# A change to a kernel

A Trainium2 kernel in raw Bass. Each change is traced through the code before it is run; then its result is given, and at the end why.

## The inputs

From the reference program:

~~~python
D_MODEL = 1024
BATCH = 1
SEQ = 256
DEPTH = 2
HEAD_DIM = 64
A_HEADS = 8
A_KV_RANK = 128
IDX_HEADS = 4
IDX_DIM = 64
IDX_TOPK_MAX = 256
B_HEADS = 8
C_HEADS = 16
MOBA_BLOCK = 256
MOBA_TOPK = 3
Q_BLOCK = 128
D_FF = -(-8 * D_MODEL // (3 * 256)) * 256
DEEPNORM_ALPHA = (2 * DEPTH) ** 0.25
DEEPNORM_BETA = (8 * DEPTH) ** -0.25
EVEN_IN = A_HEADS * HEAD_DIM + A_KV_RANK + IDX_HEADS * IDX_DIM + IDX_DIM + IDX_HEADS + 3 * B_HEADS * HEAD_DIM
ODD_IN = 3 * C_HEADS * HEAD_DIM
NEG = -1e30
kernel_name = "hybrid_dsa_stickbreak_moba_deepnorm"
_drawn_inputs = setup_inputs
def setup_inputs(seed: int = 0) -> dict:
    key = jax.random.key(seed)
    ks = jax.random.split(key, 16)
    n_even = (DEPTH + 1) // 2
    n_odd = DEPTH // 2
    f32 = jnp.float32
    nrm = lambda k, shp, s: jax.random.normal(k, shp, f32) * s
    return {
        "x": jax.random.normal(ks[0], (BATCH, SEQ, D_MODEL), f32),
        "even_w_in": nrm(ks[1], (n_even, D_MODEL, EVEN_IN), D_MODEL ** -0.5),
        "even_kv_norm": 1.0 + nrm(ks[2], (n_even, A_KV_RANK), 0.05),
        "even_w_uk": nrm(ks[3], (n_even, A_HEADS, HEAD_DIM, A_KV_RANK), A_KV_RANK ** -0.5),
        "even_w_uv": nrm(ks[4], (n_even, A_HEADS, A_KV_RANK, HEAD_DIM), A_KV_RANK ** -0.5),
        "even_w_out": nrm(ks[5], (n_even, D_MODEL, D_MODEL), D_MODEL ** -0.5 * DEEPNORM_BETA),
        "odd_w_in": nrm(ks[6], (n_odd, D_MODEL, ODD_IN), D_MODEL ** -0.5),
        "odd_w_out": nrm(ks[7], (n_odd, D_MODEL, D_MODEL), D_MODEL ** -0.5 * DEEPNORM_BETA),
        "ln_mix_g": 1.0 + nrm(ks[8], (DEPTH, D_MODEL), 0.05),
        "ln_mix_b": nrm(ks[9], (DEPTH, D_MODEL), 0.02),
        "ffn_gate": nrm(ks[10], (DEPTH, D_MODEL, D_FF), D_MODEL ** -0.5),
        "ffn_up": nrm(ks[11], (DEPTH, D_MODEL, D_FF), D_MODEL ** -0.5),
        "ffn_down": nrm(ks[12], (DEPTH, D_FF, D_MODEL), D_FF ** -0.5 * DEEPNORM_BETA),
        "ln_ffn_g": 1.0 + nrm(ks[13], (DEPTH, D_MODEL), 0.05),
        "ln_ffn_b": nrm(ks[14], (DEPTH, D_MODEL), 0.02),
    }
def setup_inputs(seed=0):
    import zlib
    import numpy as np
    out = dict(_drawn_inputs(seed))
    spreads = {}
    factors = {'even_kv_norm': 8.0}
    for name, (base, spread) in spreads.items():
        noise = np.random.default_rng([zlib.crc32(name.encode()), seed]).standard_normal(out[name].shape)
        drawn = base * np.exp(spread * noise) if base else spread * noise
        out[name] = __import__('jax').numpy.asarray(drawn.astype(out[name].dtype))
    for name, factor in factors.items():
        out[name] = (out[name] * factor).astype(out[name].dtype)
    return out
~~~

## The kernel

This version passes the check below. Parts that the changes do not touch are left out, as marked.

~~~python
from contextlib import ExitStack
import concourse.bass as bass
from concourse import mybir
F32 = mybir.dt.float32
F32R = mybir.dt.float32r
ALU = mybir.AluOpType
ACT = mybir.ActivationFunctionType
AX_X = mybir.AxisListType.X
P = 128
D = 1024
S = 256
KT = D // P
DH = 64
A_HEADS, B_HEADS, C_HEADS, I_HEADS = 8, 8, 16, 4
# ... lines 15 to 23 left out
RING, RAW = 6, 2
# ... lines 25 to 28 left out
L1_WHAT = (("v", 1), ("v", 0), ("q", 0), ("k", 0), ("q", 1), ("k", 1), ("q", 2), ("k", 2), ("v", 2), ("q", 3), ("k", 3),
# ... lines 30 to 33 left out
CHUNKS = L1_FFN + 3 * PAIRS
NORM_CHUNK = (L0_OUT + 3, L1_IN - 1, L1_OUT + 3, CHUNKS - 1)
# ... lines 36 to 39 left out
def build(nc, x, xT, stream, w_uk, w_uv, kv_norm, ln_rows, consts, out):
    with ExitStack() as ctx:
# ... lines 42 to 51 left out
        oThi = sb("oThi", [P, KT, S], F32R)
        oTlo = sb("oTlo", [P, KT, S], F32R)
        ahi, alo = oThi, oTlo
        qT = sb("qT", [P, KT, S])
        kT = sb("kT", [P, KT, S])
        v = sb("v", [P, 2, D])
# ... lines 58 to 65 left out
        small = sb("small", [P, 192])
# ... lines 67 to 70 left out
        bank = [ctx.enter_context(nc.psum_tensor(f"bank{b}", [P, 512], F32)) for b in range(8)]
# ... lines 72 to 82 left out
        first = kT[:].rearrange("p k s -> p (k s)")
        FIRST = [slice(i * CW // 2, (i + 1) * CW // 2) for i in range(2)]
        QUARTER = [slice(i * CW // 4, (i + 1) * CW // 4) for i in range(4)]
        craw = bank[7][:, 0:S].rearrange("p (t c) -> p t c", t=2)
        sgate = scratch[:, 0:2, 0:S]
        aful = scratch[:, 2:4, 0:S]
        gful, uful = kT[:, 0:2, :], kT[:, 2:4, :]
        idx = scratch[:, 4, :]
        wq_i = small[:, 64:72].rearrange("p (t i) -> p t i", t=2)
        m8 = small[:, 72:88].rearrange("p (t e) -> p t e", t=2)
# ... lines 93 to 99 stand in the diff
        msq = small[:, 160:162]
        eps = small[:, 162:164]
        raw_loaded = [[sem(f"raw_loaded{i}{j}") for j in range(2)] for i in range(RAW)]
        xT_loaded = [sem(f"xT_loaded{i}") for i in range(2)]
        first_loaded = [sem(f"first_loaded{i}") for i in range(2)]
        first_hi, first_lo = sem("first_hi"), sem("first_lo")
        dist_loaded = sem("dist_loaded")
        x_loaded, par_loaded, rows_loaded = sem("x_loaded"), sem("par_loaded"), sem("rows_loaded")
        whi_ready, wlo_ready, chunk_used = sem("whi_ready"), sem("wlo_ready"), sem("chunk_used")
        hThi_ready, hTlo_ready = sem("hThi_ready"), sem("hTlo_ready")
        proj_evac = sem("proj_evac")
# ... lines 111 to 121 left out
        scores_done, logits_done, max_done, probs_ready = (
            sem("scores_done"), sem("logits_done"), sem("max_done"), sem("probs_ready"))
        probT_done, probT_ready, pv_done = sem("probT_done"), sem("probT_ready"), sem("pv_done")
        rinv_ready, pnorm_ready, oThi_ready, oTlo_ready = (
            sem("rinv_ready"), sem("pnorm_ready"), sem("oThi_ready"), sem("oTlo_ready"))
# ... lines 127 to 129 left out
        acc_done, res_done, stat_done, mv_ready, lnv_ready, rstd_ready, norm_ready = (
            sem("acc_done"), sem("res_done"), sem("stat_done"), sem("mv_ready"), sem("lnv_ready"),
# ... lines 132 to 138 left out
        block = ctx.enter_context(nc.Block())
        SLOTS0 = 18
        FILL0 = [(4 + s // 2, s % 2) for s in range(12)] + [(10, 0), (11, 0), (10, 1), (11, 1), (12, 0), (12, 1)]
        Z_AT, R_AT, BV_AT = {0: 0, 5: 1, 8: 2, 11: 3}, {2: 0, 7: 1, 10: 2, 13: 3}, {5: 0, 10: 1, 12: 2, 15: 3}
        S_AT, T_AT, AV_AT = {5: 0, 8: 1, 11: 2, 13: 3}, {8: 0, 11: 1, 13: 2, 15: 3}, {10: 0, 12: 1, 15: 2, 16: 3}
        EARLY = (0, 5, 11)
# ... lines 145 to 154 stand in the diff
            for kind, at in (("B", BV_AT), ("A", AV_AT)):
                if s in at:
                    PV[kind, at[s]] = len(PV)
        for j in range(C_PAIRS):
            PV["C", j] = len(PV)
        SOFT_PV = [PV["A", j] for j in range(A_PAIRS)] + [PV["C", j] for j in range(C_PAIRS)]
# ... lines 161 to 164 left out
        def o_place(kind, j):
            if kind == "C":
                return bank[3], j % 2, j
            if kind == "A":
                return (bank[6], 0, j) if j < 2 else (bank[3], j - 2, j)
            return bank[1 if j == 3 else 6], 1, 4 + j
# ... lines 171 to 179 stand in the diff
            return bank[t][:].rearrange("p (j g f) -> p j g f", j=2, g=2)
        def tile_bank(t):
            return 2 * ((t + 1) % 2)
        @block.sync
        def _(sp):
            half = (slice(0, HW), slice(HW, CW))
            sp.dma_start(first[:, FIRST[0]], stream[0][:, FIRST[0]]).then_inc(first_loaded[0], 16)
            for j in range(2):
                sp.dma_start(hT[:, 4 * j:4 * j + 4], xT[:, 4 * j:4 * j + 4]).then_inc(xT_loaded[j], 16)
            sp.dma_start(first[:, FIRST[1]], stream[0][:, FIRST[1]]).then_inc(first_loaded[1], 16)
# ... lines 190 to 195 left out
            def pairs_of_chunks(first, end):
                with sp.Fori(first // RAW, end // RAW) as i:
# ... lines 198 to 203 left out
            for c in range(L1_IN - 1, L1_OUT + 1):
                for j in range(2):
                    sp.wait_ge(wlo_ready, 2 * (c - RAW) + j - 1)
                    at = L1_IN + L1_ORDER[c - L1_IN] if L1_IN <= c < L1_OUT else c
                    sp.dma_start(raw[:, c % RAW, half[j]], stream[at][:, half[j]]).then_inc(raw_loaded[c % RAW][j], 16)
            pairs_of_chunks(L1_OUT + 1, CHUNKS)
            for t in range(2):
                for a in range(2):
                    cols = slice(a * 512, (a + 1) * 512)
# ... lines 213 to 216 left out
        def _(pool):
# ... lines 218 to 244 left out
            for n in range(4):
                if n % 2 == 0:
                    if n == 0:
                        pool.wait_ge(z_done, B_HEADS)
                    pool.wait_ge(scores_done, A_HEADS if n == 0 else A_HEADS + C_HEADS)
# ... lines 250 to 253 left out
                if n < 3:
                    for b in range(4):
                        part = (slice(None), slice(2 * b, 2 * b + 2), slice(0, P))
                        pool.wait_ge(hT0_ready, 4 * n + b + 1)
                        nc.gpsimd.tensor_tensor(hTlo[part], hT[part], hThi[part].bitcast(F32), ALU.subtract
                                                ).then_inc(hTlo0_ready, 1)
        @block.scalar
        def _(act):
            def split_hi_half(c, j, i=0):
                act.wait_ge(raw_loaded[c % RAW][j], 16 * (c // RAW + c % RAW) + 16 * (RING // RAW) * i)
                nc.scalar.copy(whi[:, c % RING, j * HW:(j + 1) * HW], raw[:, c % RAW, j * HW:(j + 1) * HW]
                               ).then_inc(whi_ready, 1)
            def split_hi(c, i=0):
                if c >= RING or not isinstance(i, int):
                    act.wait_ge(chunk_used, c - RING + 1 + RING * i)
                for j in range(2):
                    split_hi_half(c, j, i)
            def evac_proj(c, n, dst, scale=1.0):
                act.wait_ge(chunk_used, c + 1)
                nc.scalar.activation(dst, bank[4 + n % 2][:].rearrange("p (t c) -> p t c", t=2), ACT.Copy,
                                     scale=scale).then_inc(proj_evac, 1)
            def exp_rows(n):
                act.wait_ge(max_done, 2 * n + 2)
                p = prob[:, n % 4]
                if n >= 4:
                    act.wait_ge(rinv_ready, n // 2 - 1)
                nc.scalar.activation(p[:, 0:P], p[:, 0:P], ACT.Exp, bias=nmax[:, n % 4, 0:1],
                                     accum_out=rsum[:, n % 4, 0:1])
                nc.scalar.activation(p[:, P:TRI], p[:, P:TRI], ACT.Exp, bias=nmax[:, n % 4, 1:2],
                                     accum_out=rsum[:, n % 4, 1:2]).then_inc(probs_ready, 1)
            def evac_probT(n):
                act.wait_ge(probT_done, n + 1)
                if n >= 4:
                    act.wait_ge(pv_done, SOFT_PV[(n - 4) // 2] + 1)
                nc.scalar.copy(probT[:, n % 4], probT_bank(n)[:, 0:TRI]).then_inc(probT_ready, 1)
            def evac_oT_hi(kind, j):
                o, half, kt = o_place(kind, j)
                act.wait_ge(pv_done, PV[kind, j] + 1)
                nc.scalar.copy(oThi[:, kt, :], o[:, half * S:(half + 1) * S]).then_inc(oThi_ready, 1)
# ... lines 293 to 298 stand in the diff
                act.wait_ge(mv_ready, k + 1)
                nc.scalar.activation(lnv[:, t:t + 1], mv[:, t, 1:2], ACT.Ln, bias=eps[:, 0:1]).then_inc(lnv_ready, 1)
                act.wait_ge(lnv_ready, k + 1)
                nc.scalar.activation(rstd[:, t:t + 1], lnv[:, t:t + 1], ACT.Exp, scale=-0.5).then_inc(rstd_ready, 1)
            def norm(n):
                norm_rstd(n, 0)
                if n == 1:
                    split_hi(NORM_CHUNK[n] + AHEAD - 1)
                for b in range(4):
                    part = (slice(None), slice(2 * b, 2 * b + 2), slice(0, P))
                    turned = turned_pair(n, 0, b)
                    act.wait_ge(tr0_done, 2 * n + b // 2 + 1)
                    nc.scalar.copy(hThi[part], turned).then_inc(hThi0_ready, 1)
                    nc.scalar.copy(hT[part], turned).then_inc(hT0_ready, 1)
                norm_rstd(n, 1)
                split_hi(NORM_CHUNK[n] + AHEAD)
                for b in range(4):
                    act.wait_ge(tr1_done, 2 * n + b // 2 + 1)
                    nc.scalar.copy(hThi[:, 2 * b:2 * b + 2, P:S], turned_pair(n, 1, b)).then_inc(hThi_ready, 1)
            act.preload_act_table_set("natural_log_exp_and_others")
            def first_quarter(i):
                act.wait_ge(first_loaded[i // 2], 16)
                nc.scalar.copy(whi[:, 0, QUARTER[i]], first[:, QUARTER[i]]).then_inc(first_hi, 1)
            first_quarter(0)
            first_quarter(1)
            for b in range(4):
                act.wait_ge(xT_loaded[b // 2], 16)
                nc.scalar.copy(hThi[:, 2 * b:2 * b + 2], hT[:, 2 * b:2 * b + 2]).then_inc(hThi_ready, 1)
# ... lines 327 to 330 left out
            act.wait_ge(chunk_used, 1)
            nc.scalar.copy(crawT, bank[4][:, S:2 * S])
            nc.scalar.copy(wT, bank[4][DH:DH + I_HEADS, 0:S])
            nc.scalar.copy(kiT[0:DH], bank[4][0:DH, 0:S])
            nc.scalar.copy(kiT[DH:P], bank[4][0:DH, 0:S]).then_inc(proj_evac, 1)
# ... lines 336 to 359 left out
            nc.scalar.copy(ukT, bank[6][:]).then_inc(ukT_ready, 1)
            act.wait_ge(ctr_done, 1)
            nc.scalar.copy(cT, bank[7][:, S:2 * S]).then_inc(cT_ready, 1)
# ... lines 363 to 377 left out
            def fill_split_hi(c, half):
                if half == 0:
                    act.wait_ge(chunk_used, c - RING + 1)
# ... lines 381 to 394 left out
            def stick_exp(m):
                for n in (2 * m, 2 * m + 1):
                    act.wait_ge(rem_done, n + 1)
                    if n >= 2:
                        act.wait_ge(pv_done, PV["B", m - 1] + 1)
# ... lines 400 to 433 left out
            def ffn_rows(L, base):
                for t in range(2):
                    if t == 0:
                        act.wait_ge(rows_done, 2 * L + 1)
                    else:
                        act.wait_ge(chunk_used, base + 2)
# ... lines 440 to 444 left out
                for t in range(2):
# ... lines 446 to 448 left out
                    nc.scalar.copy(ahi[:, t, :], bank[4 + t][:, 0:S]).then_inc(ahi_ready, 1)
            def ffn_tile(L, c, t, i=0, more=1, ahi_first=False):
# ... lines 451 to 453 left out
                nc.scalar.copy(gful[:, t % 2], bank[tile_bank(t)][:, S:2 * S]).then_inc(glo_ready, 1)
# ... lines 455 to 459 left out
                act.wait_ge(chunk_used, c + 1 + RING * i)
                nc.scalar.copy(uful[:, t % 2], bank[tile_bank(t) + 1][:, S:2 * S]).then_inc(ulo_ready, 1)
                act.wait_ge(amul_ready, n + 1)
                nc.scalar.copy(ahi[:, FF_SLOT[t], :], aful[:, t % 2]).then_inc(ahi_ready, 1)
                if more and ahi_first:
                    split_hi(c + AHEAD, i)
            def ffn(L):
# ... lines 467 to 476 left out
                c = base + 4 + RING * LOOPS
                for at in range(3):
                    more = c + at + AHEAD < CHUNKS
                    if at < 2:
                        ffn_tile(L, c + at, 4 + 4 * LOOPS + at, 0, more, at == 1)
                    elif more:
                        split_hi(c + at + AHEAD)
            split_hi(NORM_CHUNK[0] + AHEAD - 1)
# ... lines 485 to 489 left out
            def evac_l1(q):
                what, g = L1_WHAT[q]
                dst = {"q": qT[:, 2 * g:2 * g + 2, :], "k": kT[:, 2 * g:2 * g + 2, :], "v": v[:, :, g * S:(g + 1) * S]}
                if q == 2:
                    act.wait_ge(norm_ready, 8)
                evac_proj(L1_IN + q, 10 + q, dst[what], DH ** -0.5 if what == "q" else 1.0)
            for q in range(4):
                split_hi(L1_IN + q + AHEAD)
                if q < 2:
                    if q == 0:
                        act.wait_ge(rows_done, 2)
                    else:
                        act.wait_ge(chunk_used, L1_IN + 2)
                    nc.scalar.copy(v[:, q, 0:2 * S], bank[4 + q][:]).then_inc(proj_evac, 1)
                else:
                    evac_l1(q)
            for s in range(SLOTS1):
                q, half = FILL1[s]
# ... lines 508 to 522 stand in the diff
            act.preload_act_table_set("natural_log_exp_and_others")
            norm_rstd(3, 0)
            norm_rstd(3, 1)
        @block.vector
        def _(dve):
            def split_lo_half(c, j, i=0):
                cols = slice(j * HW, (j + 1) * HW)
                dve.wait_ge(whi_ready, 2 * c + j - 1 + 2 * RING * i)
                nc.vector.tensor_tensor(wlo[:, c % RING, cols], raw[:, c % RAW, cols],
                                        whi[:, c % RING, cols].bitcast(F32), ALU.subtract).then_inc(wlo_ready, 1)
# ... lines 533 to 535 left out
            def logits(n, slope, table):
# ... lines 537 to 540 left out
                nc.vector.scalar_tensor_tensor(out=p, in0=table, scalar=float(slope), in1=score_bank(n)[:, 0:TRI],
                                               op0=ALU.mult, op1=ALU.add).then_inc(logits_done, 1)
                dve.wait_ge(logits_done, n + 1)
# ... lines 544 to 547 left out
            def normalise(j):
                b = slice(2 * (j % 2), 2 * (j % 2) + 2)
                dve.wait_ge(probs_ready, 2 * j + 2)
                if j >= 2:
                    dve.wait_ge(pnorm_ready, 2 * j - 2)
                nc.vector.reciprocal(rinv[:, b], rsum[:, b]).then_inc(rinv_ready, 1)
                dve.wait_ge(rinv_ready, j + 1)
                for n in (2 * j, 2 * j + 1):
                    p = prob[:, n % 4]
                    nc.vector.tensor_scalar(p[:, 0:P], p[:, 0:P], rinv[:, n % 4, 0:1], None, ALU.mult)
                    nc.vector.tensor_scalar(p[:, P:TRI], p[:, P:TRI], rinv[:, n % 4, 1:2], None, ALU.mult
                                            ).then_inc(pnorm_ready, 1)
            def evac_oT_lo(kind, j):
                o, half, kt = o_place(kind, j)
                dve.wait_ge(oThi_ready, PV[kind, j] + 1)
                nc.vector.tensor_tensor(oTlo[:, kt, :], o[:, half * S:(half + 1) * S], oThi[:, kt, :].bitcast(F32),
                                        ALU.subtract).then_inc(oTlo_ready, 1)
            def evac_both_lo(s):
# ... lines 566 to 571 stand in the diff
                    dve.wait_ge(x_loaded, 16)
                for t in range(2):
# ... lines 574 to 591 stand in the diff
                        cols = slice(a * 512, (a + 1) * 512)
                        nc.vector.scalar_tensor_tensor(out=h[:, t, cols], in0=h[:, t, cols], scalar=mv[:, t, 0:1],
                                                       in1=grow[:, cols], op0=ALU.subtract, op1=ALU.mult
                                                       ).then_inc(scaled, 1)
                    dve.wait_ge(rstd_ready, k + 1)
                    for a in range(2):
                        cols = slice(a * 512, (a + 1) * 512)
                        dve.wait_ge(scaled, 2 * k + a + 1)
                        nc.vector.scalar_tensor_tensor(out=h[:, t, cols], in0=h[:, t, cols],
                                                       scalar=rstd[:, t:t + 1], in1=brow[:, cols], op0=ALU.mult,
                                                       op1=ALU.add).then_inc(norm_ready, 1)
                if n == 1:
                    split_lo_half(NORM_CHUNK[n] + AHEAD - 1, 1)
                if last:
                    return
                for b in range(4):
                    part = (slice(None), slice(2 * b, 2 * b + 2), slice(P, S))
                    dve.wait_ge(hThi_ready, 4 * (n + 1) + 2 * (b // 2) + 2)
                    nc.vector.tensor_tensor(hTlo[part], turned_pair(n, 1, b), hThi[part].bitcast(F32), ALU.subtract
                                            ).then_inc(hTlo_ready, 1)
                split_lo(NORM_CHUNK[n] + AHEAD)
            def first_quarter(i):
                dve.wait_ge(first_hi, i + 1)
                nc.vector.tensor_tensor(wlo[:, 0, QUARTER[i]], first[:, QUARTER[i]],
                                        whi[:, 0, QUARTER[i]].bitcast(F32), ALU.subtract).then_inc(first_lo, 1)
            first_quarter(0)
            for b in range(4):
                dve.wait_ge(hThi_ready, b + 1)
                nc.vector.tensor_tensor(hTlo[:, 2 * b:2 * b + 2], hT[:, 2 * b:2 * b + 2],
                                        hThi[:, 2 * b:2 * b + 2].bitcast(F32), ALU.subtract).then_inc(hTlo_ready, 1)
# ... lines 622 to 628 left out
            cols = (slice(0, P), slice(P, TRI))
# ... lines 630 to 667 left out
            def select():
# ... lines 669 to 672 left out
                nc.vector.tensor_tensor(dsel[:], dsel[:], dcaus, ALU.add).then_inc(dsel_ready, 1)
# ... lines 674 to 708 left out
            def ffn_rows(L, base):
# ... lines 710 to 717 left out
                for t in range(2):
# ... lines 719 to 721 left out
                    nc.vector.tensor_tensor(alo[:, t, :], bank[4 + t][:, 0:S], ahi[:, t, :].bitcast(F32),
                                            ALU.subtract).then_inc(alo_ready, 1)
            def ffn_tile(L, c, t, i=0, more=1, alo_first=False):
# ... lines 725 to 727 left out
                nc.vector.tensor_tensor(gful[:, t % 2], bank[tile_bank(t)][:, 0:S], gful[:, t % 2], ALU.add
# ... lines 729 to 732 left out
                nc.vector.tensor_tensor(uful[:, t % 2], bank[tile_bank(t) + 1][:, 0:S], uful[:, t % 2], ALU.add
# ... lines 734 to 740 left out
                nc.vector.tensor_tensor(alo[:, FF_SLOT[t], :], aful[:, t % 2], ahi[:, FF_SLOT[t], :].bitcast(F32),
                                        ALU.subtract).then_inc(alo_ready, 1)
                if more and alo_first:
                    split_lo(c + AHEAD, i)
            def ffn(L):
# ... lines 746 to 755 left out
                c = base + 4 + RING * LOOPS
                for at in range(3):
                    more = c + at + AHEAD < CHUNKS
                    if at < 2:
                        ffn_tile(L, c + at, 4 + 4 * LOOPS + at, 0, more, at == 1)
                    elif more:
                        split_lo(c + at + AHEAD)
            split_lo(NORM_CHUNK[0] + AHEAD - 1)
            norm(0)
            ffn(0)
            norm(1)
            for q in range(4):
# ... lines 768 to 779 stand in the diff
            ffn(1)
            norm(3)
        @block.tensor
        def _(pe):
            mm = nc.tensor.matmul
            HT_PASSES = ((whi, hThi), (whi, hTlo), (wlo, hThi))
            AT_PASSES = ((whi, ahi), (whi, alo), (wlo, ahi))
            def chunk(c, i=0):
                pe.wait_ge(wlo_ready, 2 * c + 2 * RING * i)
            def cols_out(dst, slot, off, first=False):
                for k in range(KT):
                    if first and k % 2 == 0:
                        pe.wait_ge(hTlo_ready, k // 2 + 1)
                    for j, (w, a) in enumerate(HT_PASSES):
                        last = mm(dst, w[:, slot, off + k * P:off + (k + 1) * P], a[:, k, :],
                                  start=(k == 0 and j == 0), stop=(k == KT - 1 and j == 2))
                return last
            def halves_out(dst, slot, off):
                for k in range(KT):
                    mm(dst[:], whi[:, slot, off + k * P:off + (k + 1) * P],
                       hTs[:, k].rearrange("p j s -> p (j s)"), start=(k == 0), stop=False)
                for k in range(KT):
                    last = mm(dst[:, 0:S], wlo[:, slot, off + k * P:off + (k + 1) * P], hThi[:, k, :],
                              start=False, stop=(k == KT - 1))
                return last
            def rows_out(dst, slot, t, n=0):
                def products(k, hi):
                    for j, (w, a) in enumerate(HT_PASSES):
                        if (a is hThi) == hi:
                            last = mm(dst, a[:, k, t * P:(t + 1) * P], w[:, slot, k * S:(k + 1) * S],
# ... lines 810 to 825 left out
            def rows_wide(n, t, slots, dst):
# ... lines 827 to 829 left out
                for k in range(KT):
                    cols = slice(k * S, (k + 1) * S)
                    if k % 2 == 0:
                        pe.wait_ge(hi_ready, base + k // 2 + 1)
                    mm(dst, hThi[:, k, toks], whi[:, slots, cols], start=(k == 0), stop=False)
                    mm(dst, hThi[:, k, toks], wlo[:, slots, cols], start=False, stop=False)
                for k in range(KT):
                    if k % 2 == 0:
                        pe.wait_ge(lo_ready, base + k // 2 + 1)
                    last = mm(dst, hTlo[:, k, toks], whi[:, slots, k * S:(k + 1) * S], start=False, stop=(k == KT - 1))
                return last
            def proj_quarter(c, n, half, part, is_v):
                if half == 0 and part == 0:
                    chunk(c)
                    if n >= 2:
                        pe.wait_ge(proj_evac, n - 1)
                dst = bank[4 + n % 2][:, half * S:(half + 1) * S]
                for k in range(part * 4, part * 4 + 4):
                    for j, (w, a) in enumerate(HT_PASSES):
                        if is_v:
                            at, by = a[:, k, half * P:(half + 1) * P], w[:, c % RING, k * S:(k + 1) * S]
                        else:
                            at, by = w[:, c % RING, (half * KT + k) * P:(half * KT + k + 1) * P], a[:, k, :]
                        last = mm(dst, at, by, start=(k == 0 and j == 0), stop=(k == KT - 1 and j == 2))
                if half == 1 and part == 1:
                    last.then_inc(chunk_used, 1)
            def proj_half(c, n, half, is_v):
                if half == 0:
                    chunk(c)
                    if n >= 2:
                        pe.wait_ge(proj_evac, n - 1)
                dst = bank[4 + n % 2][:, half * S:(half + 1) * S]
                if is_v:
                    last = rows_out(dst, c % RING, half)
                else:
                    last = cols_out(dst, c % RING, half * KT * P)
                if half == 1:
                    last.then_inc(chunk_used, 1)
            def out_part(c, kts, t, a, start=False, stop=False):
                for j in range(2):
                    for q, (w, o) in enumerate(AT_PASSES):
                        last = mm(bank[4 + 2 * t + a][:], o[:, kts[j], t * P:(t + 1) * P],
                                  w[:, c % RING, j * D + a * 512:j * D + (a + 1) * 512],
# ... lines 873 to 878 stand in the diff
                        last = out_part(c, kts, t, a, start)
                last.then_inc(chunk_used, 1)
            def last_out(parts, n, rest=None):
                for c, kts, alos in parts:
                    chunk(c)
                    if alos:
                        pe.wait_ge(alo_ready, alos)
                    end = c == parts[-1][0]
                    for a in range(2):
                        last = out_part(c, kts, 0, a, stop=end)
# ... lines 889 to 894 stand in the diff
                        last = out_part(c, kts, 1, a, stop=(c == parts[-1][0]))
                        if a == 1:
                            last.then_inc(chunk_used, 1)
                    if a == 0:
                        last.then_inc(acc_done, 1)
# ... lines 900 to 906 stand in the diff
                        pe.wait_ge(a_exp, B_HEADS)
                elif n < A_HEADS - 2:
                    pe.wait_ge(oTlo_ready, n)
                for b in range(3):
                    last = nc.tensor.transpose(probT_bank(n)[:, b * P:(b + 1) * P], prob[:, n % 4, b * P:(b + 1) * P],
                                               ident)
                last.then_inc(probT_done, 1)
            def score_pair(j, q_at, k_at):
                for t in range(2):
                    for e in range(2):
                        rows = slice(DH * e, DH * e + DH)
                        last = mm(score_bank(2 * j + e)[:, t * P:t * P + (t + 1) * P],
                                  qT[rows, q_at, t * P:(t + 1) * P], kT[rows, k_at, 0:(t + 1) * P],
                                  start=True, stop=True)
                        if t == 1:
                            last.then_inc(scores_done, 1)
            def value_pair(kind, j, v_at, a):
                o, half, _ = o_place(kind, j)
                for e in range(2):
                    rows = o[DH * e:DH * e + DH, half * S:(half + 1) * S]
                    mm(rows, v[:, 0, v_at + e * DH:v_at + (e + 1) * DH], a[e][:, 0:S], start=True, stop=False)
                for e in range(2):
                    rows = o[DH * e:DH * e + DH, half * S:(half + 1) * S]
                    last = mm(rows[:, P:S], v[:, 1, v_at + e * DH:v_at + (e + 1) * DH], a[e][:, S:TRI],
                              start=False, stop=True)
                last.then_inc(pv_done, 1)
            def dots(j):
                for t in range(2):
                    for e in range(2):
                        p = DH * e
                        last = mm(bank[2 * j + e][:, t * P:t * P + (t + 1) * P], qiT[p:p + DH, j, t * P:(t + 1) * P],
# ... lines 938 to 941 left out
            for j in range(WARM):
                mm(bank[j % 4][:], zeros[:, 0:P], zeros[:], start=True, stop=True)
            for tile in range(2):
                for b in range(KT // 2):
                    for j, (w, a) in enumerate(((whi, hThi), (wlo, hThi), (whi, hTlo))):
# ... lines 947 to 957 left out
            last.then_inc(chunk_used, 1)
# ... lines 959 to 961 left out
            cols_out(bank[5][:, S:2 * S], 1, KT * P).then_inc(chunk_used, 1)
# ... lines 963 to 971 left out
            pe.wait_ge(proj_evac, 2)
# ... lines 973 to 997 left out
            def stick_scores(m):
                pe.wait_ge(proj_evac, 8 if m >= 2 else 4)
                if m:
                    pe.wait_ge(a_exp, 2 * m)
                for e in range(2):
                    rows = slice(DH * e, DH * e + DH)
                    mm(bank[e][:, 0:S], kT[rows, m, 0:P], qT[rows, m, :], start=True, stop=False,
                       skip_group_check=True)
                for e in range(2):
                    rows = slice(DH * e, DH * e + DH)
                    mm(bank[e][:, S:TRI], kT[rows, m, P:S], qT[rows, m, P:S], start=False, stop=False,
                       skip_group_check=True).then_inc(z_done, 1)
            def stick_rest(m):
                for n in (2 * m, 2 * m + 1):
                    sp_t, z = scratch[:, 2 + n % 2, :], bank[n % 2]
                    pe.wait_ge(sp_masked, n + 1)
                    mm(z[:, 0:S], negtri, sp_t[:, 0:S], start=False, stop=False, skip_group_check=True)
                    mm(z[:, P:S], negones, sp_t[:, S:TRI], start=False, stop=False, skip_group_check=True)
                    mm(z[:, S:TRI], negtri, sp_t[:, S:TRI], start=False, stop=True, skip_group_check=True
                       ).then_inc(rem_done, 1)
            def stick_values(m):
                pe.wait_ge(proj_evac, 10 if m >= 2 else 5)
                pe.wait_ge(a_masked, 2 * m + 2)
                if m:
                    pe.wait_ge(oTlo_ready, PV["B", m])
                    if m < 3:
                        pe.wait_ge(probT_ready, 2 * m)
# ... lines 1025 to 1027 left out
            def dsa_values(j):
                pe.wait_ge(vA_ready, 2)
                pe.wait_ge(probT_ready, 2 * j + 2)
                if j < 2:
                    pe.wait_ge(oTlo_ready, PV["A", j] - 1)
                elif j == 2:
                    pe.wait_ge(logits_done, A_HEADS)
                else:
                    pe.wait_ge(oTlo_ready, PV["A", 3])
                value_pair("A", j, 512 + j * P, (probT[:, 2 * j % 4], probT[:, (2 * j + 1) % 4]))
# ... lines 1038 to 1044 stand in the diff
            def fill_l0(c, half, part):
                if c < L0_OUT:
                    proj_quarter(c, c, half, part, c in (4, 9))
                    return
                kts, pair = L0_KTS[c]
                if part == 0:
                    if half == 0:
                        chunk(c)
                        pe.wait_ge(oTlo_ready, PV[pair] + 1)
                        if c == 10:
                            pe.wait_ge(proj_evac, L0_OUT - 1)
                    elif c == 10:
                        pe.wait_ge(oTlo_ready, PV["A", 1] + 1)
                        pe.wait_ge(probT_ready, A_HEADS - 2)
                elif c == 10 and half == 0:
                    pe.wait_ge(proj_evac, L0_OUT)
                if (c, half, part) != (12, 1, 1):
                    last = out_part(c, kts, half, part, c == 10)
                    if half == 1 and part == 1:
                        last.then_inc(chunk_used, 1)
            def visit_l0(s):
# ... lines 1066 to 1078 left out
                if s in S_AT:
                    j = S_AT[s]
                    pe.wait_ge(proj_evac, 9 if j >= 2 else 6)
# ... lines 1082 to 1084 left out
                    else:
                        pe.wait_ge(logits_done, 2 * j)
# ... lines 1087 to 1094 left out
            pe.wait_ge(oTlo_ready, A_PAIRS + B_PAIRS)
# ... lines 1096 to 1110 left out
            def gate_up(L, c, t, i=0):
# ... lines 1112 to 1114 left out
                halves_out(bank[tile_bank(t)], c % RING, 0).then_inc(gate_done, 1)
                halves_out(bank[tile_bank(t) + 1], c % RING, KT * P).then_inc(chunk_used, 1)
# ... lines 1117 to 1120 left out
            def ffn(L, n):
# ... lines 1122 to 1127 left out
                rows_wide(2 * L + 1, 1, two, bank[1][:]).then_inc(chunk_used, 2)
                def four_tiles(i, first=False):
                    for j in range(2):
                        c = base + 4 + 3 * j
                        down(L, c, j, i, first and j == 0)
# ... lines 1133 to 1135 left out
                halves_out(bank[tile_bank(2)], (base + 2) % RING, 0).then_inc(gate_done, 1)
                turn_rows(L, 0)
                turn_rows(L, 1)
                halves_out(bank[tile_bank(2) + 1], (base + 2) % RING, KT * P).then_inc(chunk_used, 1)
                chunk(base + 3)
                halves_out(bank[tile_bank(3)], (base + 3) % RING, 0).then_inc(gate_done, 1)
                halves_out(bank[tile_bank(3) + 1], (base + 3) % RING, KT * P).then_inc(chunk_used, 1)
                four_tiles(0, first=True)
                with pe.Fori(1, LOOPS) as i:
                    four_tiles(i)
                c, p = base + 4 + RING * LOOPS, 2 * LOOPS
# ... lines 1147 to 1153 left out
            pe.wait_ge(proj_evac, 10)
            both = slice((L1_IN + 1) % RING, L1_IN % RING + 1, RING - 1)
            rows_wide(2, 0, both, bank[4][:]).then_inc(rows_done, 1)
            norm_transposes(1, 1)
            rows_wide(2, 1, both, bank[5][:]).then_inc(chunk_used, 2)
# ... lines 1159 to 1161 left out
            def fill_l1(q, half, part):
                c = L1_IN + q
                if q < 12:
                    proj_quarter(c, 10 + q, half, part, L1_WHAT[q][0] == "v")
                    return
                q -= 12
                if part == 0:
                    if half == 0:
                        chunk(c)
# ... lines 1171 to 1198 stand in the diff
            ffn(1, 2)
def _blocks(w, cols):
    return w[:, cols].reshape(KT, P, -1).transpose(1, 0, 2)
def _tiles(w, start, n):
    import numpy as np
    return np.stack([_blocks(w, slice(start + P * j, start + P * (j + 1))) for j in range(n)], 1)
def _rows(w, kt):
    return w[kt * P:(kt + 2) * P].reshape(2, P, -1).transpose(1, 0, 2)
def weight_stream(w_in0, w_out0, w_in1, w_out1, gate, up, down):
# ... lines 1208 to 1211 left out
    def add(*parts):
        chunks.append(np.concatenate([p.reshape(P, -1) for p in parts], 1))
    keys = np.concatenate([w_in0[:, ki:ki + DH + I_HEADS], w_in0[:, ki:ki + DH - I_HEADS]], 1)
    add(_tiles(keys, 0, 1), _blocks(w_in0, slice(ckv, ckv + P)))
    add(_tiles(w_in0, qi, 2))
    add(_tiles(w_in0, 0, 2))
    add(_tiles(w_in0, 256, 2))
    for g in range(2):
        add(_tiles(w_in0, qb + S * g, 2))
        add(_tiles(w_in0, kb + S * g, 2))
        add(_blocks(w_in0, slice(vb + S * g, vb + S * (g + 1))))
    def out_rows(w):
        for q in range(4):
            add(_rows(w, 2 * q))
    def ffn(L):
        def gu(t):
            add(_tiles(gate[L], t * P, 1), _tiles(up[L], t * P, 1))
        for t in range(2):
            cols = slice(t * P, (t + 1) * P)
            add(np.concatenate([_blocks(gate[L], cols), _blocks(up[L], cols)], 2))
        for p in range(1, PAIRS):
            gu(2 * p)
            gu(2 * p + 1)
            if p < PAIRS - 2:
                add(_rows(down[L], 2 * (p - 1)))
        for p in range(PAIRS - 3, PAIRS):
            add(_rows(down[L], 2 * p))
# ... lines 1239 to 1288 left out
~~~

## The check

Each version is built for the chip and then run in the instruction-level simulator with its race detector on. The run must end, and the outputs must be finite and agree with the reference within bounds. A version can fail by a data race, a semaphore race, a deadlock, NaN or inf, wrong values, a read of memory that it has not written, or a refusal by the build. The simulator fills memory that was never written with NaN and refuses most reads of bytes that still belong to an earlier tile.

## Change 1, to the kernel above

~~~diff
--- before.py
+++ after.py
@@ -93,7 +93,7 @@
         nmax = small[:, 0:8].rearrange("p (b t) -> p b t", b=4)
         rsum = small[:, 8:16].rearrange("p (b t) -> p b t", b=4)
         rinv = small[:, 16:24].rearrange("p (b t) -> p b t", b=4)
-        stats = small[:, 128:152].rearrange("p (t c) -> p t c", t=2)
+        stats = small[:, 104:140].rearrange("p (t c) -> p t c", t=2)
         mv = small[:, 152:156].rearrange("p (t c) -> p t c", t=2)
         lnv = small[:, 156:158]
         rstd = small[:, 158:160]
@@ -145,10 +145,11 @@
         BOTH_AT = (10, 12)
         SLOTS1 = 22
         FILL1 = [(4 + s // 2, s % 2) for s in range(SLOTS1)]
-        C_START = (0, 2, 5, 7, 10, 12, 15, 17)
-        CS_AT = {u: j for j, u in enumerate(C_START)}
-        CT_AT = {u + 2: j for j, u in enumerate(C_START)}
-        CV_AT = {u + 3: j for j, u in enumerate(C_START)}
+        C_START = (0, 5, 10, 15)
+        CS_AT = {u: r for r, u in enumerate(C_START)}
+        CL_AT = {u + e: 2 * r + e for r, u in enumerate(C_START) for e in range(2)}
+        CT_AT = {u + 4: r for r, u in enumerate(C_START)}
+        CV_AT = {u + 5: r for r, u in enumerate(C_START)}
         A_PAIRS, B_PAIRS, C_PAIRS = A_HEADS // 2, B_HEADS // 2, C_HEADS // 2
         PV = {}
         for s in range(SLOTS0):
@@ -171,9 +172,9 @@
         def both_kts(s):
             return slice(AV_AT[s], 5 + BV_AT[s], 4 + BV_AT[s] - AV_AT[s])
         def probT_bank(n):
-            return bank[2] if n >= A_HEADS else bank[2 * (n % 2)] if n >= A_HEADS - 2 else bank[7 - n % 2]
+            return bank[(3, 0, 1, 2)[n % 4]] if n >= A_HEADS else bank[2 * (n % 2)] if n >= A_HEADS - 2 else bank[7 - n % 2]
         def score_bank(n):
-            return bank[n % 2] if n >= A_HEADS else bank[2 + n % 2]
+            return bank[(0, 1, 6, 7)[n % 4]] if n >= A_HEADS else bank[2 + n % 2]
         def turned_pair(n, t, b):
             return bank[TR_BANK[n] + 2 * t + b // 2][:, b % 2 * S:(b % 2 + 1) * S].rearrange("p (k s) -> p k s", k=2)
         def rows_bank(t):
@@ -293,6 +294,10 @@
             def evac_both_hi(s):
                 act.wait_ge(pv_done, PV["A", AV_AT[s]] + 1)
                 nc.scalar.copy(oThi[:, both_kts(s), :], bank[6][:].rearrange("p (k s) -> p k s", k=2)
+                               ).then_inc(oThi_ready, 2)
+            def evac_moba_hi(r):
+                act.wait_ge(pv_done, PV["C", 2 * r + 1] + 1)
+                nc.scalar.copy(oThi[:, 2 * r:2 * r + 2, :], bank[3][:].rearrange("p (k s) -> p k s", k=2)
                                ).then_inc(oThi_ready, 2)
             def norm_rstd(n, t):
                 k = 2 * n + t
@@ -508,15 +513,14 @@
                 if half == 0 and 4 < q <= 12:
                     evac_l1(q - 1)
                 if s in CV_AT:
-                    evac_oT_hi("C", CV_AT[s])
+                    evac_moba_hi(CV_AT[s])
                 if s in CT_AT:
-                    evac_probT(A_HEADS + 2 * CT_AT[s])
+                    for n in range(4 * CT_AT[s], 4 * CT_AT[s] + 4):
+                        evac_probT(A_HEADS + n)
                 fill_split_hi(L1_IN + q + AHEAD, half)
-                if s in CT_AT:
-                    evac_probT(A_HEADS + 2 * CT_AT[s] + 1)
-                if s in CS_AT:
-                    exp_rows(A_HEADS + 2 * CS_AT[s])
-                    exp_rows(A_HEADS + 2 * CS_AT[s] + 1)
+                if s in CL_AT:
+                    exp_rows(A_HEADS + 2 * CL_AT[s])
+                    exp_rows(A_HEADS + 2 * CL_AT[s] + 1)
             norm(2)
             act.preload_act_table_set("silu_and_others")
             ffn(1)
@@ -566,6 +570,11 @@
                 dve.wait_ge(oThi_ready, PV["A", AV_AT[s]] + 1)
                 nc.vector.tensor_tensor(oTlo[:, both_kts(s), :], bank[6][:].rearrange("p (k s) -> p k s", k=2),
                                         oThi[:, both_kts(s), :].bitcast(F32), ALU.subtract).then_inc(oTlo_ready, 2)
+            def evac_moba_lo(r):
+                pairs = slice(2 * r, 2 * r + 2)
+                dve.wait_ge(oThi_ready, PV["C", 2 * r + 1] + 1)
+                nc.vector.tensor_tensor(oTlo[:, pairs, :], bank[3][:].rearrange("p (k s) -> p k s", k=2),
+                                        oThi[:, pairs, :].bitcast(F32), ALU.subtract).then_inc(oTlo_ready, 2)
             def norm(n):
                 last = n == 3
                 if n == 0:
@@ -574,18 +583,29 @@
                     k = 2 * n + t
                     for a in range(2):
                         hh = h[:, t, a * 512:(a + 1) * 512]
-                        if t and a:
+                        if t and a and last:
+                            dve.wait_ge(acc_done, 3 * n + 4)
+                        elif t and a:
                             dve.wait_ge(chunk_used, NORM_CHUNK[n] + 1)
                         else:
                             dve.wait_ge(acc_done, 3 * n + 2 * t + a + 1)
                         nc.vector.scalar_tensor_tensor(out=hh, in0=hh, scalar=ALPHA, in1=bank[4 + 2 * t + a][:],
                                                        op0=ALU.mult, op1=ALU.add).then_inc(res_done, 1)
                         dve.wait_ge(res_done, 2 * k + a + 1)
-                        nc.vector.bn_stats(stats[:, t, 6 * a:6 * a + 6], hh).then_inc(stat_done, 1)
+                        if t and a and last:
+                            nc.vector.bn_stats(stats[:, t, 6:12], hh[:, 0:S]).then_inc(stat_done, 1)
+                            dve.wait_ge(chunk_used, NORM_CHUNK[n] + 1)
+                            nc.vector.tensor_tensor(hh[:, S:2 * S], hh[:, S:2 * S], bank[2][:, 0:S], ALU.add
+                                                    ).then_inc(res_done, 1)
+                            dve.wait_ge(res_done, 2 * k + 3)
+                            nc.vector.bn_stats(stats[:, t, 12:18], hh[:, S:2 * S]).then_inc(stat_done, 1)
+                        else:
+                            nc.vector.bn_stats(stats[:, t, 6 * a:6 * a + 6], hh).then_inc(stat_done, 1)
                         if n == 1 and t == 1 and a == 0:
                             split_lo_half(NORM_CHUNK[n] + AHEAD - 1, 0)
-                    dve.wait_ge(stat_done, 2 * k + 2)
-                    nc.vector.bn_aggr(mv[:, t], stats[:, t]).then_inc(mv_ready, 1)
+                    parts = 3 if last and t else 2
+                    dve.wait_ge(stat_done, 2 * k + parts)
+                    nc.vector.bn_aggr(mv[:, t], stats[:, t, 0:6 * parts]).then_inc(mv_ready, 1)
                     dve.wait_ge(mv_ready, k + 1)
                     dve.wait_ge(rows_loaded, 32 * (n + 1))
                     for a in range(2):
@@ -768,12 +788,12 @@
                 split_lo(L1_IN + q + AHEAD)
             for s in range(SLOTS1):
                 q, half = FILL1[s]
-                if s - 1 in CS_AT:
-                    normalise(A_PAIRS + CS_AT[s - 1])
                 if s in CV_AT:
-                    evac_oT_lo("C", CV_AT[s])
-                if s in CS_AT:
-                    for hd in (2 * CS_AT[s], 2 * CS_AT[s] + 1):
+                    evac_moba_lo(CV_AT[s])
+                if s - 1 in CL_AT:
+                    normalise(A_PAIRS + CL_AT[s - 1])
+                if s in CL_AT:
+                    for hd in (2 * CL_AT[s], 2 * CL_AT[s] + 1):
                         logits(A_HEADS + hd, 2.0 ** (-8.0 * (hd + 1) / C_HEADS), dcaus)
                 split_lo_half(L1_IN + q + AHEAD, half)
             norm(2)
@@ -873,6 +893,15 @@
                                   start=(start and q == 0 and j == 0), stop=(stop and q == 2 and j == 1),
                                   skip_group_check=True)
                 return last
+            def out_half(c, kts, half, first, end):
+                dst = (bank[7], bank[2])[half][:, 0:S]
+                for j in range(2):
+                    for q, (w, o) in enumerate(AT_PASSES):
+                        at = j * D + 512 + half * S
+                        last = mm(dst, o[:, kts[j], P:S], w[:, c % RING, at:at + S],
+                                  start=(half == 1 and first and q == 0 and j == 0), stop=(end and q == 2 and j == 1),
+                                  skip_group_check=True)
+                return last
             def out_chunk(c, kts, start=False):
                 for t in range(2):
                     for a in range(2):
@@ -889,6 +918,15 @@
                         if end:
                             last.then_inc(acc_done, 1)
                 for a in range(2):
+                    if a == 1 and n == 3:
+                        for half in range(2):
+                            for c, kts, _ in parts:
+                                last = out_half(c, kts, half, c == parts[0][0], c == parts[-1][0])
+                                if half == 1:
+                                    last.then_inc(chunk_used, 1)
+                            if half == 0:
+                                last.then_inc(acc_done, 1)
+                        break
                     if a == 1 and rest:
                         out_part(*rest, 1, 1).then_inc(chunk_used, 1)
                     for c, kts, _ in parts:
@@ -900,7 +938,8 @@
             def transpose_probs(n):
                 pe.wait_ge(pnorm_ready, n + 1)
                 if n >= A_HEADS:
-                    pe.wait_ge(probT_ready, n)
+                    if n % 4 == 0 and n > A_HEADS:
+                        pe.wait_ge(oTlo_ready, PV["C", (n - A_HEADS) // 2])
                 elif n % 2 == 0:
                     pe.wait_ge(probT_ready, n)
                     if n == A_HEADS - 2:
@@ -1038,7 +1077,7 @@
             def moba_values(j):
                 pe.wait_ge(proj_evac, 10 + (2 if j < 4 else L1_WHAT.index(("v", j // 2)) + 1))
                 pe.wait_ge(probT_ready, A_HEADS + 2 * j + 2)
-                pe.wait_ge(oTlo_ready, PV["C", j])
+                pe.wait_ge(oTlo_ready, PV["C", j - j % 2])
                 n = A_HEADS + 2 * j
                 value_pair("C", j, j * P, (probT[:, n % 4], probT[:, (n + 1) % 4]))
             L0_KTS = {10: ((4, 5), ("B", 1)), 11: ((0, 1), ("A", 1)), 12: ((6, 7), ("B", 3)), 13: ((2, 3), ("A", 3))}
@@ -1171,28 +1210,33 @@
                         pe.wait_ge(oTlo_ready, PV["C", 2 * q + 1] + 1)
                         if q == 0:
                             pe.wait_ge(proj_evac, 21)
+                    elif q == 0:
+                        pe.wait_ge(logits_done, A_HEADS + C_HEADS)
                 elif q == 0 and half == 0:
                     pe.wait_ge(proj_evac, 22)
                 if (q, half, part) != (2, 1, 1):
                     last = out_part(c, (2 * q, 2 * q + 1), half, part, q == 0)
                     if half == 1 and part == 1:
                         last.then_inc(chunk_used, 1)
+            def moba_scores(r):
+                pe.wait_ge(proj_evac, 10 + L1_WHAT.index(("k", r)) + 1)
+                for j in (2 * r, 2 * r + 1):
+                    if r:
+                        pe.wait_ge(logits_done, A_HEADS + 2 * j - 2)
+                        pe.wait_ge(probT_ready, A_HEADS + 4 * r)
+                    score_pair(A_PAIRS + j, j, j)
             for s in range(SLOTS1):
                 if s in CV_AT:
-                    moba_values(CV_AT[s])
+                    moba_values(2 * CV_AT[s])
+                    moba_values(2 * CV_AT[s] + 1)
+                if s in CS_AT and s:
+                    moba_scores(CS_AT[s])
                 if s in CT_AT:
-                    transpose_probs(A_HEADS + 2 * CT_AT[s])
+                    for n in range(4 * CT_AT[s], 4 * CT_AT[s] + 4):
+                        transpose_probs(A_HEADS + n)
+                fill_l1(*FILL1[s], 0)
                 if s == 0:
-                    fill_l1(*FILL1[s], 0)
-                if s in CS_AT:
-                    j = CS_AT[s]
-                    pe.wait_ge(proj_evac, 10 + L1_WHAT.index(("k", j // 2)) + 1)
-                    pe.wait_ge(logits_done, A_HEADS + 2 * j)
-                    score_pair(A_PAIRS + j, j, j)
-                if s:
-                    fill_l1(*FILL1[s], 0)
-                if s in CT_AT:
-                    transpose_probs(A_HEADS + 2 * CT_AT[s] + 1)
+                    moba_scores(0)
                 fill_l1(*FILL1[s], 1)
             pe.wait_ge(oTlo_ready, A_PAIRS + B_PAIRS + C_PAIRS)
             last_out(((L1_OUT + 3, (6, 7), 0),), 2, rest=(L1_OUT + 2, (4, 5)))
~~~

### Trace

1. The hunks in order.
- `stats` moves from `small[:, 128:152]` to `small[:, 104:140]`, 18 columns per t.
- C_START becomes (0, 5, 10, 15), with tables CS_AT, CL_AT, CT_AT, CV_AT.
- `probT_bank` for n >= 8 becomes banks (3,0,1,2)[n%4]; `score_bank` becomes (0,1,6,7)[n%4].
- ACT gains `evac_moba_hi` (bank 3, `oThi_ready` +2), and its slot loop is reordered.
- DVE gains `evac_moba_lo` (`oTlo_ready` +2). `norm` gets a three-part finish for n=3, t=1, and its slot loop changes.
- PE gains `out_half` (banks 7, 2) and a break in `last_out`. Waits change in `transpose_probs`, `moba_values` and `fill_l1`, `moba_scores` is new, and the slot loop changes.

2. Stats. 36 columns over t=2 give 18 each, ending at 140, before `mv` at 152. Printed neighbours are `m8` at 72:88 and `wq_i` at 64:72, with no overlap. Do other views use 104:128? Lines 72 to 82 are left out, so this stays unseen. The bytes read by `bn_aggr`, `stats[:, t, 0:6 * parts]`, are written first: 0:12 for ordinary rows, and 0:6, 6:12, 12:18 for the final one.

3. Slot tables. Scores are at 0, 5, 10, 15. Logits and exp are at 0,1 / 5,6 / 10,11 / 15,16. Transposes are at 4, 9, 14, 19 and values at 5, 10, 15, 20. SLOTS1 is 22, so every round fits. PV["C", j] is 8+j.

4. Round 0. At slot 0, PE runs a fill and then `moba_scores(0)`, waiting `proj_evac` 10+3+1 = 14. ACT reaches 14 with `evac_l1(3)` before its slot loop. The heads are n=8..11, in banks 0, 1, 6, 7. Could an old reader remain in 6 or 7? Those banks held the layer-0 FFN sums read by `norm(1)`. The normalised rows were then transposed and consumed by `rows_wide(2, 1, ...)`, which waits `hi_ready` and `lo_ready`. That chain closes the residual reads and the turned-pair reads alike.
   DVE takes logits 8,9 at slot 0, normalises pair 4 and takes 10,11 at slot 1, and normalises pair 5 at slot 2. PE at slot 4 waits `pnorm_ready` 9..12, which is available.

5. Round 0 transposes go to banks 3, 0, 1, 2. Banks 0 and 1 held scores 8 and 9, and `pnorm_ready` for those heads follows their logits. The removed `probT_ready, n` wait guarded a single shared bank; four distinct banks now serve one round. ACT evacuates four at slot 4, before its split, waiting `pv_done` of `SOFT_PV[2]` and `SOFT_PV[3]`, both layer 0.

6. Slot 5. `moba_values(0)` waits `probT_ready` 10 and `oTlo_ready` 8. It writes bank 3, whose transpose n=8 has been evacuated. `moba_values(1)` waits 12 and again PV["C", 0] = 8. Does its start in the other half harm the first half? The Trainium skill's PSUM page says that `first_mm` clears bits and not data over the bank. Pair 0 is complete, so nothing is lost. ACT reads only after `pv_done` PV["C", 1]+1 = 10, so it never reads bank 3 while PE writes it. DVE waits `oThi_ready` 10, which is 8+2. The two readers are ordered.

7. Slot 5 scores, r=1. For j=2, n=12 and `logits_done` 10 frees banks 0,1 of scores. For j=3, `logits_done` 12 frees 6,7. `probT_ready` 12 frees banks 0,1,2 of transposes. `proj_evac` 16 needs k1, evacuated by ACT at slot 4 (q=6). Deadlock? Of PE, ACT slot 4 depends on slot 4 and earlier only. DVE slot 5 first does `evac_moba_lo(0)`, which depends on the values that PE issues before these scores, and then the logits.
   The prob slot of n=12 needs n=8 transposed, which was done at slot 4. The guard in `logits` is in left-out lines 537 to 540.

8. Middle and last rounds. At slot 9, n=12 waits `oTlo_ready` PV["C", 2] = 10, reached after `evac_moba_lo(0)`. n=15 reuses bank 2 after n=11, closed by the `probT_ready` 12 wait in `moba_scores(1)`. `evac_probT(12)` waits `SOFT_PV[4]`+1 = 9, issued at slot 5.
   r=2: k2 has index 7, evacuated at slot 8 and needed at 10. v2 has index 8, evacuated at slot 10 and needed at 15.
   r=3: k3 has index 10, evacuated at slot 14 and needed at 15. Its scores wait `probT_ready` 20, from slot 14. Transposes 20..23 at slot 19 wait `oTlo_ready` 14, from slot 15. Values at 20 lead to `oTlo_ready` 16, the final wait.

9. Do the output sums in banks 6,7 trample scores? The q=12 half 0 parts use banks 4 and 5 at slot 16, after `proj_evac` 21 and 22. ACT supplies 22 by `evac_l1(11)` at the head of slot 16. Half 1 at slot 17 writes 6 and 7, and part 0 waits `logits_done` 24. DVE logits 22,23 run at slot 16 from scores issued at 15, and need normalise(10), which needs ACT exp at slot 15. No cycle appears. Output chunks need `oTlo_ready` 10 at slot 16, 12 at slot 18 and 14 at slot 20, supplied at slots 5, 10 and 15.

10. Softmax statistics. `exp_rows(n)` waits `rinv_ready` n//2-1. For n=12 that is 5, meaning the reciprocal of pair 4 is taken, so its rsum slot is free. Logits and normalise alternate by pair as before.

11. Final norm. `acc_done` gives 10, 11 for t=0, 12 for t=1 a=0, and 13 after half 0. DVE waits 3*3+4 = 13, then `chunk_used` CHUNKS. PE increments `chunk_used` once per part in half 1, the same total.
   Arithmetic: bank 7 columns 0:256 receive the last parts. Its upper 256 hold only earlier chunks. Bank 2 receives the last parts of the upper columns from a fresh start, and DVE adds them. The weight offset `j * D + 512 + half * S` matches. No part is lost or doubled.

12. Is bank 2 free? It last held tile 20's gate. ACT's copy leads through `glo_ready` to DVE, the multiply and `alo_ready`, and `last_out` waits `alos` in the t=0 pass before any `out_half`. While PE writes bank 2, DVE reads bank 7; the banks differ. The add has one PSUM operand, which VectorE permits.

13. Counts for k=7. `res_done` reaches 16, then 17 = 2k+3. `stat_done` reaches 15, 16, 17 = 2k+3. Each in-place write is waited on before its `bn_stats`. The counts 512, 256 and 256 differ. The Trainium skill does not say how the aggregate weighs them, but six-value groups per part leave room for a count. The value that `ffn` passes as n to `last_out` is in left-out lines 1147 to 1153; DVE's wait for 13 needs it to be 3.

14. Weighing. No fault follows from the printed lines. The riskiest new access is the reuse of bank 3 by scores' transposes and value sums. It is closed by `pe.wait_ge(oTlo_ready, PV["C", (n - A_HEADS) // 2])` on one side and the `probT_ready` wait of `moba_values` on the other. Residual risk lies in columns 104:128 of `small`, the unseen `logits` wait, and the unequal-count aggregate. The forecast is that the version passes.

Verdict before the run: it passes the check (chance of passing: 83 in 100).

### Result

The version passed the check. It also gave the right result on a Trainium2 chip.

## Why change 1 passed

A near version failed with a data race:

~~~text
PsumBankConflict: PSUM bank conflict (core 0): PE WRITE(bank3) and the earlier Activation READ(bank3) both use PSUM bank 3, partitions 0-31, and nothing orders them: the earlier instruction is Activation instruction #342 and engine PE is only synchronized with Activation instructions through #340.
Prior Instruction I-960 : ACT TensorCopy wait:S[pv_done]>=8 out=[dt.float32@probT_set+1152:[[1536, 128], [1, 384]]] in=[dt.float32@bank3_set:[[512, 128], [1, 384]]]  update:S[probT_ready]++1
[cut]
~~~

From that version to this one:

~~~diff
--- before.py
+++ after.py
@@ -173,5 +173,5 @@
             return slice(AV_AT[s], 5 + BV_AT[s], 4 + BV_AT[s] - AV_AT[s])
         def probT_bank(n):
-            return bank[n % 4] if n >= A_HEADS else bank[2 * (n % 2)] if n >= A_HEADS - 2 else bank[7 - n % 2]
+            return bank[(3, 0, 1, 2)[n % 4]] if n >= A_HEADS else bank[2 * (n % 2)] if n >= A_HEADS - 2 else bank[7 - n % 2]
         def score_bank(n):
             return bank[(0, 1, 6, 7)[n % 4]] if n >= A_HEADS else bank[2 + n % 2]
@@ -939,6 +939,6 @@
                 pe.wait_ge(pnorm_ready, n + 1)
                 if n >= A_HEADS:
-                    if n % 4 == 3 and n > A_HEADS + 3:
-                        pe.wait_ge(oTlo_ready, PV["C", (n - A_HEADS) // 2 - 1])
+                    if n % 4 == 0 and n > A_HEADS:
+                        pe.wait_ge(oTlo_ready, PV["C", (n - A_HEADS) // 2])
                 elif n % 2 == 0:
                     pe.wait_ge(probT_ready, n)
@@ -1224,5 +1224,5 @@
                     if r:
                         pe.wait_ge(logits_done, A_HEADS + 2 * j - 2)
-                        pe.wait_ge(probT_ready, A_HEADS + 2 * j - 2)
+                        pe.wait_ge(probT_ready, A_HEADS + 4 * r)
                     score_pair(A_PAIRS + j, j, j)
             for s in range(SLOTS1):
~~~

Bank 3 serves both the transposes and the value sums. `moba_values(0)` waits only for `probT_ready` 8+0+2 = 10, so it covers the evacuations of n=8 and n=9, not those of n=10 and n=11. With `bank[(3, 0, 1, 2)[n % 4]]`, n=8 is the user of bank 3, and that wait covers it.

The near version used `bank[n % 4]`, which put n=11 in bank 3. The message fits exactly: ACT instruction #342 writes `probT_set+1152`, which is 3*384, slot 3, and waits `pv_done` >= 8, the value for n=11. PE was synchronized only through #340, two ACT instructions earlier, which fits n=9, the tenth evacuation. The PE writer is cut from the message; it is likely the first value product of `moba_values(0)`.

Two waits were changed along with the map. The transpose of n=12 now rewrites bank 3, and it waits `oTlo_ready` PV["C", 2] = 10, after both halves have been read; its `pnorm_ready` 13 wait also comes after `evac_moba_lo(0)` in DVE's program order. Bank 1 now holds n=10, and the scores of round 1 wait for 8+4 = 12. The old first wait, 10, does not reach n=10 by itself, but `moba_values(1)`, which PE issues before these scores, already waits for 12. So the change of map is what removes the reported conflict; it was not run without the two changed waits. The rule, from the message and the PSUM skill page, is that two engines on one bank and quadrant must be ordered, whatever the columns.

The trace in hindsight. The forecast was right. Step 6 decided it: "bank 3, whose transpose n=8 has been evacuated", with `probT_ready` 10 and `oTlo_ready` 8. Step 8 closed the return to bank 3 with `oTlo_ready` 10, and step 7 closed banks 0 to 2 with `probT_ready` 12. Step 2 left columns 104:128, step 7 the guard in `logits`, and step 13 the n passed by `ffn` and the weighting of unequal parts; all rested on left-out lines or unstated behaviour. The simulator pass and the right result on the chip settle these for this kernel. Step 4 argued banks 6 and 7 partly through unprinted transposes and did not treat the earlier users of banks 0 and 1; the pass shows no conflict there.

To carry over. When several transposes are batched and one of their PSUM banks is also the destination of the next products, check that the consumer's wait count reaches the evacuation of the tile in that very bank; after remapping banks, recompute the count of every wait that guards reuse.
